# A change to a kernel

A Trainium2 kernel in Tile. Each change is traced through the code before it is run; then its result is given, and at the end why.

## The inputs

From the reference program:

~~~python
D_MODEL = 1024
BATCH = 1
SEQ = 512
DEPTH = 1
HEAD_DIM = 64
N_HEADS_A = 8
N_HEADS_B = 8
DIL_PATTERNS = ((128, 1), (512, 4), (2048, 16))
BAND_BLOCK = 128
ROT_DIM = HEAD_DIM // 4
ROPE_THETA = 500000.0
NSA_GROUPS = 2
NSA_HPG = N_HEADS_B // NSA_GROUPS
CMP_LEN = 32
CMP_STRIDE = 16
CMP_HIDDEN = 4 * HEAD_DIM
SLC_BLOCK = 64
SLC_TOPK = 16
WIN = 512
Q_CHUNK = 128
D_FF = 2816
CONV_W = 3
ALPHA = (2 * DEPTH) ** 0.25
BETA = (8 * DEPTH) ** -0.25
LN_EPS = 1e-5
NEG = -1e30
MIX_WIDTH = (N_HEADS_A + N_HEADS_B) * HEAD_DIM
IN_SPLITS = (N_HEADS_A * HEAD_DIM,) * 3 + (N_HEADS_B * HEAD_DIM,) + (NSA_GROUPS * HEAD_DIM,) * 6 + (N_HEADS_B * 3,)
IN_WIDTH = sum(IN_SPLITS)
kernel_name = 'hybrid_dilated_nsa_convffn'
_first_inputs = setup_inputs
_narrow_inputs = setup_inputs
~~~

The reference program's inputs, by name, type and shape:

~~~text
x: float32 [1, 512, 1024]
c: float32 [1, 1024]
w_ada: float32 [1, 1024, 6144]
b_ada: float32 [1, 6144]
w_in: float32 [1, 1024, 2840]
pe_cmp: float32 [1, 32, 64]
w_ck1: float32 [1, 2048, 256]
w_ck2: float32 [1, 256, 64]
w_cv1: float32 [1, 2048, 256]
w_cv2: float32 [1, 256, 64]
w_o: float32 [1, 1024, 1024]
ln1_g: float32 [1, 1024]
ln1_b: float32 [1, 1024]
w_up: float32 [1, 1024, 5632]
conv_w: float32 [1, 3, 2816]
conv_b: float32 [1, 2816]
w_down: float32 [1, 2816, 1024]
ln2_g: float32 [1, 1024]
ln2_b: float32 [1, 1024]
~~~

## The kernel

This version passes the check below. Parts that the changes do not touch are left out, as marked.

~~~python
import math
from contextlib import ExitStack
import numpy as np
import concourse.bass as bass
import concourse.tile as tile
from concourse import mybir
F32 = mybir.dt.float32
F32R = mybir.dt.float32r
PSUM = bass.MemoryType.PSUM
ALU = mybir.AluOpType
AF = mybir.ActivationFunctionType
S, D, HD, FF = 512, 1024, 64, 2816
NT = S // 128
KD = D // 128
KF = FF // 128
ALPHA = 2.0 ** 0.25
EPS = 1e-5
BIG = 1e30
def in_columns():
# ... lines 20 to 37 stand in the diff
    m['ccol'] = c_(f('c').reshape(KD, 128).T)
    w_ada = f('w_ada')[0].reshape(D, 6, D)
    m['ada_col'] = c_(np.stack([w_ada[:, s].T.reshape(KD, 128, D) for s in (1, 0)], 1))
    m['ada_row'] = c_(np.stack([k_tiles(w_ada[:, s]) for s in (2, 5, 4, 3)], 0))
    b_ada = f('b_ada')[0].reshape(6, KD, 128)
# ... lines 43 to 58 stand in the diff
    m['w_o'] = c_(np.stack([w_o[r] for r in rows_b + rows_a], 0))
    w_up = f('w_up')[0].reshape(KD, 128, 2, KF, 128)
    m['w_up'] = c_(w_up.transpose(3, 2, 1, 0, 4))
    cw = np.concatenate([f('conv_w')[0], f('conv_b')], 0)
    m['conv'] = c_(cw.reshape(4, KF, 128).transpose(2, 1, 0))
    m['w_down'] = c_(k_tiles(f('w_down')[0]))
    for n in ('ln1_g', 'ln1_b', 'ln2_g', 'ln2_b'):
        m[n] = c_(f(n))
    m.update(constants())
    return m
def constants():
    f4 = np.float32
    m = {'ident': np.eye(128, dtype=f4)}
    inv = (1.0 / (np.float32(500000.0) ** (np.arange(0, 16, 2, dtype=f4) / f4(16)))).astype(f4)
    ang = np.arange(S, dtype=f4)[:, None] * inv[None, :]
    cos, sin = np.cos(ang).astype(f4), np.sin(ang).astype(f4)
    cs = np.stack([np.concatenate([cos, cos], 1), np.concatenate([-sin, sin], 1)], 0)
    m['rope'] = np.ascontiguousarray(cs.reshape(2, NT, 128, 16).transpose(2, 0, 1, 3))
    dist = np.arange(128)[:, None] + 384 - np.arange(512)[None, :]
    mult = ((dist >= 0) & (dist <= 128)).astype(int) + ((dist >= 0) & (dist % 4 == 0)) + ((dist >= 0) & (dist % 16 == 0))
    mk = np.full((128, 2, 512), BIG, f4)
    mk[:, 0][mult > 0] = (-np.log(mult[mult > 0].astype(np.float64))).astype(f4)
    mk[:, 1][dist >= 0] = 0.0
    m['masks'] = mk
    t = np.arange(S).reshape(NT, 128).T
# ... lines 84 to 93 stand in the diff
    V, A, P, T = nc.vector, nc.scalar, nc.gpsimd, nc.tensor
    cst = ctx.enter_context(tc.tile_pool(name="cst", bufs=1))
    sb = ctx.enter_context(tc.tile_pool(name="sb", bufs=1))
    ps = ctx.enter_context(tc.tile_pool(name="ps", bufs=2, space=PSUM))
# ... lines 98 to 106 stand in the diff
        return slot('q4', 4, list(shape), dt, name)
    def row4(name):
        return slot('row', 2, [128, 1024], F32, name)
    def wraw(shape=(128, 1024)):
        return slot('wr', 3, list(shape), F32, 'wraw')
    def whl(shape=(128, 1024)):
        return slot('wh', 2, list(shape), F32R, 'whi'), slot('wl', 2, list(shape), F32R, 'wlo')
    def wk(name):
        return slot('wk', 4, [128, 512], F32, name)
    def pk(name):
        return slot('p', 3, [128, 512], F32, name)
    def bank(tag, name=None, shape=(128, 512)):
        return ps.tile(list(shape), F32, name=name or tag, tag=tag)
    def f(x):
        return x.bitcast(F32)
    def load(dst, src):
        nc.sync.dma_start(dst, src)
    def bcast(src_row, n):
        return bass.AP(tensor=src_row.tensor, offset=src_row.offset, ap=[[0, 128], [1, n]])
    def const(name, shape):
        t = cst.tile(list(shape), F32, name=name)
        load(t, a[name])
        return t
    def dump(name, t):
        if name in dbg:
            load(dbg[name], t)
    def split(raw, hi, lo, lo_engine=V):
        A.activation(hi, raw, AF.Copy)
        lo_engine.tensor_sub(lo, raw, f(hi))
    def mm3(o_, sh, sl, mh, ml, start, stop):
        T.matmul(o_, sh, mh, start=start, stop=False)
        T.matmul(o_, sh, ml, start=False, stop=False)
        T.matmul(o_, sl, mh, start=False, stop=stop)
    c1 = [pk('c1') for _ in range(2)]
    for h in range(2):
        load(c1[h][0:1, :], a['crow'][:, 512 * h:512 * h + 512])
    ccol = const('ccol', [128, KD])
    ident = const('ident', [128, 128])
    xt = []
    for t in range(NT):
        xt.append(q4('x'))
        load(xt[t], a['x'][128 * t:128 * t + 128, :])
    bcol = const('b_col', [128, 4, KD])
    nhalf = cst.tile([128, 1], F32, name='nhalf')
    V.memset(nhalf, -0.5)
    ones = cst.tile([128, 128], F32, name='ones')
    V.memset(ones, 1.0)
    crow = row4('crow')
    for h in range(2):
        pr = bank('tr', 'cb')
        T.matmul(pr, ones[0:1, :], c1[h][0:1, :], start=True, stop=True)
# ... lines 158 to 183 stand in the diff
            V.scalar_tensor_tensor(mod[:, s, j:j + 1], part[:, 0:1], part[:, 1:2], bcol[:, s, j:j + 1],
# ... lines 185 to 228 stand in the diff
        eng.tensor_mul(tmp[:, 1, :, :, 0:8], y[:, :, :, 8:16], st[:, :, :, 0:8].to_broadcast([128, 2, n, 8]))
        eng.tensor_mul(tmp[:, 1, :, :, 8:16], y[:, :, :, 0:8], st[:, :, :, 8:16].to_broadcast([128, 2, n, 8]))
        eng.tensor_add(y[:, :, :, 0:16], tmp[:, 0], tmp[:, 1])
    def product(w, ts, banks):
        wh, wl = w
        for t in range(NT):
            tk = slice(128 * t, 128 * t + 128)
            o_ = banks[t // 2][:, 256 * (t % 2):256 * (t % 2) + 256]
            for i, k in enumerate(ts):
                mm3(o_, uh[k][:, tk], ul[k][:, tk], wh[:, i, :], wl[:, i, :],
                    k == 0 and t % 2 == 0, k == KD - 1 and t % 2 == 1)
    def quad(i):
        banks = [bank('acc', 'quad') for _ in range(2)]
        for ts in (range(0, 4), range(4, 8)):
            w = wraw((128, 4, 256))
            load(w, a['w_quad'][i][:, ts[0]:ts[0] + 4, :])
            wh, wl = whl((128, 4, 256))
            split(w, wh, wl, P)
            product((wh, wl), ts, banks)
        return banks
    def evac_quad(banks, n, scale, eng):
        ys = []
        for b in range(2):
            src = banks[b].rearrange("p (t h d) -> p t h d", t=2, d=64)
            y = wk('yq').rearrange("p (t h d) -> p t h d", t=2, d=64)
            if n > 0:
                A.activation(y[:, :, 0:n], src[:, :, 0:n], AF.Copy, scale=-0.125)
            if n < 4:
                A.activation(y[:, :, n:4], src[:, :, n:4], AF.Copy)
            rotate(y, b, eng)
            ys.append(y)
        return ys
    def transposed(ys, p, tag='tr'):
        pt = bank(tag, 'qT')
        for t in range(NT):
            T.transpose(pt[:, 128 * t:128 * t + 128],
                        ys[t // 2][:, t % 2, 2 * p:2 * p + 2, :].rearrange("p h d -> p (h d)"), ident)
        return pt
    def q_stack(pt):
        e, o = t2('qe'), t2('qo')
        A.activation(e[0:64], pt[0:64], AF.Copy)
        A.activation(o[64:128], pt[64:128], AF.Copy)
        V.tensor_sub(e[64:128], pt[0:64], f(e[0:64]))
        V.tensor_sub(o[0:64], pt[64:128], f(o[64:128]))
        return e, o
    def k_stack(pt):
        res = []
        for b in (0, 64):
            c0 = 64 - b
            hh, ll = t2('khh'), t2('kll')
            A.activation(hh[b:b + 64], pt[b:b + 64], AF.Copy)
            A.activation(hh[c0:c0 + 64], pt[b:b + 64], AF.Copy)
            V.tensor_sub(ll[b:b + 64], pt[b:b + 64], f(hh[b:b + 64]))
            V.tensor_copy(ll[c0:c0 + 64], f(ll[b:b + 64]))
# ... lines 283 to 289 stand in the diff
        A.activation(d4[:, :, 0:4:3, :], s4, AF.Copy)
        V.tensor_sub(d4[:, :, 1, :], s4[:, :, 0, :], f(d4[:, :, 0, :]))
        V.tensor_sub(d4[:, :, 2, :], s4[:, :, 1, :], f(d4[:, :, 3, :]))
    def blocks_of(src, pe):
        res = []
        for q in range(4):
            raw = wk('braw')[:, 0:248].rearrange("p (l g n) -> p l g n", l=4, g=2)
            st = bs('bst', F32R, (128, 4, 124))
            for g in range(2):
                for par in range(2):
                    s_ = src[64 * g:64 * g + 64].rearrange("p (n l two) -> p two l n", l=8, two=2)
                    l0 = 4 * q
                    nb = l0 // 8
                    s_ = s_[:, par, l0 % 8:l0 % 8 + 4, nb:nb + 31]
                    pp = pe[64 * g:64 * g + 64].rearrange("p (l two) -> p two l", two=2)[:, par, l0:l0 + 4]
                    V.tensor_add(raw[64 * par:64 * par + 64, :, g, :], s_,
                                 pp.unsqueeze(2).to_broadcast([64, 4, 31]))
            raw2 = raw.rearrange("p l g n -> p l (g n)")
            V.tensor_copy(st[:, :, 0:62], raw2)
            V.tensor_sub(st[:, :, 62:124], raw2, f(st[:, :, 0:62]))
            res.append(st)
        return res
    def hidden(src, pe, w1):
        bl = blocks_of(src, pe)
        acc = bank('acc', 'hid')
        for q in range(4):
            w = wraw((128, 4, 256))
            load(w, a[w1][q])
            wh, wl = whl((128, 4, 256))
            split(w, wh, wl, P)
            for l in range(4):
                st = bl[q][:, l, :]
                T.matmul(acc[0:124, 0:256], st, wh[:, l, :], start=(q == 0 and l == 0), stop=False)
# ... lines 323 to 329 stand in the diff
        A.activation(x_, pt[:, 0:124], AF.Copy)
        z = wk('gz')[:, 0:124]
        V.tensor_mul(z, x_, x_)
        V.tensor_scalar(z, z, 0.044715, 1.0, op0=ALU.mult, op1=ALU.add)
        V.tensor_mul(z, z, x_)
        V.tensor_scalar_max(z, z, -50.0)
        A.activation(z, z, AF.Exp, scale=-2.0 * math.sqrt(2.0 / math.pi))
        V.tensor_scalar_add(z, z, 1.0)
# ... lines 338 to 428 stand in the diff
        V.tensor_tensor(p3, sp3, cmask[:, t, :].unsqueeze(1).to_broadcast([128, 8, 32]), op=ALU.add)
        V.tensor_reduce(m_[:, 0:8], p3, axis=mybir.AxisListType.X, op=ALU.min)
        V.tensor_tensor(p3, p3, m_[:, 0:8].unsqueeze(2).to_broadcast([128, 8, 32]), op=ALU.subtract)
        A.activation(p, p, AF.Exp, scale=-1.0)
        V.tensor_reduce(m_[:, 8:16], p3, axis=mybir.AxisListType.X, op=ALU.add)
        V.reciprocal(m_[:, 16:24], m_[:, 8:16])
        V.scalar_tensor_tensor(m_[:, 24:32], m_[:, 16:24], cvalid[:, t:t + 1], gates[:, t, 0:24:3],
                               op0=ALU.mult, op1=ALU.mult)
        P.tensor_mul(p3, p3, m_[:, 24:32].unsqueeze(2).to_broadcast([128, 8, 32]))
        pt = bank('tr', 'pcT')
# ... lines 439 to 449 stand in the diff
            ph = q4('pTh', F32R, (128, 4, 256))
            pl = q4('pTl', F32R, (128, 4, 256))
            for b in range(2):
                i = 2 * pr + b
                n = 128 * (i + 1)
                sp = bank('s', 'sp')
                qi = q[:, 128 * i:128 * i + 128]
                T.matmul(sp[:, 0:n], qi, hh[:, 0:n], start=True, stop=False)
                T.matmul(sp[:, 0:n], qi, ll[:, 0:n], start=False, stop=True)
                p = pk('p')
                m_ = cst.tile([128, 4], F32, name='sa_', tag='sa_', bufs=8)
                V.tensor_tensor_reduce(p[:, 0:n], sp[:, 0:n], masks[:, mask0 + 512 - n:mask0 + 512], 1.0, 3e38,
                                       op0=ALU.add, op1=ALU.min, accum_out=m_[:, 0:1])
                A.activation(p[:, 0:n], p[:, 0:n], AF.Exp, bias=m_[:, 0:1], scale=-1.0, accum_out=m_[:, 1:2])
                V.reciprocal(m_[:, 2:3], m_[:, 1:2])
                if gate is None:
                    P.tensor_scalar(p[:, 0:n], p[:, 0:n], m_[:, 2:3], 1.0, op0=ALU.mult, op1=ALU.mult)
                else:
                    P.tensor_scalar(p[:, 0:n], p[:, 0:n], m_[:, 2:3], gates[:, i, gate:gate + 1],
                                    op0=ALU.mult, op1=ALU.mult)
                pt = bank('tr', 'pT')
                for j in range(i + 1):
                    T.transpose(pt[:, 128 * j:128 * j + 128], p[:, 128 * j:128 * j + 128], ident)
                pt3 = pt[:, 0:n].rearrange("p (j q) -> p j q", q=128)
                dh = ph[:, 0:i + 1, 128 * b:128 * b + 128]
                A.activation(dh, pt3, AF.Copy)
                V.tensor_sub(pl[:, 0:i + 1, 128 * b:128 * b + 128], pt3, f(dh))
            top = 2 * pr + 1
            for j in range(top + 1):
                o0 = 128 if j == top else 0
                o_ = pv[:, 256 * pr + o0:256 * pr + 256]
# ... lines 481 to 532 stand in the diff
            load(w, a['ada_row'][s, k])
            if k == 0:
# ... lines 535 to 551 stand in the diff
        for h in range(2):
# ... lines 553 to 575 stand in the diff
    for k in range(KD):
        w = wraw()
        load(w, a['w_o'][k])
        P.tensor_mul(w, w, g1)
        tk_ = bs if k < 2 else t2
        hl = [[tk_('woh') for _ in range(2)], [tk_('wol') for _ in range(2)]]
        for h in range(2):
            split(w[:, 512 * h:512 * h + 512], hl[0][h], hl[1][h], V)
        wo.append(hl)
    def row_of(name):
        r = row4(name)
        load(r, bcast(a[name], D))
        return r
    g1r, b1r = row_of('ln1_g'), row_of('ln1_b')
    uh2 = [u2k('u2h') for _ in range(KD)]
    ul2 = [u2k('u2l') for _ in range(KD)]
    x1 = []
    def residual_norm(src, accs_, g_, b_):
        for h in range(2):
            hs = slice(512 * h, 512 * h + 512)
            V.scalar_tensor_tensor(src[:, hs], src[:, hs], ALPHA, accs_[h], op0=ALU.mult, op1=ALU.add)
        ag = stats(src)
        for i in range(len(g_)):
            w = D // len(g_)
            hs = slice(w * i, w * i + w)
            V.scalar_tensor_tensor(src[:, hs], src[:, hs], ag[:, 0:1], g_[i], op0=ALU.subtract, op1=ALU.mult)
            V.scalar_tensor_tensor(src[:, hs], src[:, hs], ag[:, 3:4], b_[i], op0=ALU.mult, op1=ALU.add)
    for t in range(NT):
        ac = [bank('acc' if t % 2 == 0 else 'pv', 'wo') for _ in range(2)]
        tk = slice(128 * t, 128 * t + 128)
# ... lines 606 to 612 left out
        ag = stats(xr)
# ... lines 614 to 617 left out
        for h in range(2):
            pt = bank('tr', 'x1T')
            y = wk('u2y')
            for j in range(4):
                T.transpose(pt[:, 128 * j:128 * j + 128], xh[h][:, 128 * j:128 * j + 128], ident)
            for j in range(4):
                jj = 4 * h + j
                c = slice(128 * j, 128 * j + 128)
                A.activation(y[:, c], pt[:, c], AF.Identity, bias=mod[:, 3, jj:jj + 1], scale=mod[:, 2, jj:jj + 1])
                A.activation(uh2[jj][:, tk], y[:, c], AF.Copy)
                V.tensor_sub(ul2[jj][:, tk], y[:, c], f(uh2[jj][:, tk]))
    dump('x1', x1[3])
    dump('u2', f(uh2[5]))
    conv = const('conv', [128, KF, 4])
    hh_, hl_ = [], []
    def up_weights(fi, gv):
        w = wraw((128, 8, 128))
        load(w, a['w_up'][fi, gv])
        wh, wl = whl((128, 8, 128))
        split(w, wh, wl, V)
        return wh, wl
    def up_mm(ps_, w, c0, c1):
        for k in range(KD):
            mm3(ps_[:, c0:c1], w[0][:, k, :], w[1][:, k, :], uh2[k][:, c0:c1], ul2[k][:, c0:c1],
                k == 0, k == KD - 1)
    def activate(fi, pg, pv):
        c = pk('cv')
        A.activation(c, pg, AF.Identity, bias=conv[:, fi, 3:4], scale=conv[:, fi, 2:3])
        V.scalar_tensor_tensor(c[:, 1:512], pg[:, 0:511], conv[:, fi, 1:2], c[:, 1:512], op0=ALU.mult, op1=ALU.add)
# ... lines 647 to 656 stand in the diff
        pg, pv = bank(tg, 'pg'), bank(tg, 'pvv')
        for ps_, gv in ((pg, 0), (pv, 1)):
            w = up_weights(fi, gv)
            if fi == 0:
                up_mm(ps_, w, 0, 384)
                up_mm(ps_, w, 384, 512)
# ... lines 663 to 674 stand in the diff
    g2r, b2r = halves('ln2_g'), halves('ln2_b')
    dacc = [[bank(tg, 'd') for _ in range(2)] for tg in ('acc', 's', 'pv', 'tr')]
    NL = 4
    def down_weights(k, hi, lo):
        w = wraw()
        load(w, a['w_down'][k])
        P.tensor_mul(w, w, g2)
        return w
    for k in range(KF - NL):
        w = down_weights(k, None, None)
        wh, wl = whl()
        split(w, wh, wl, V)
        for t in range(NT):
            tk = slice(128 * t, 128 * t + 128)
            for h in range(2):
                hs = slice(512 * h, 512 * h + 512)
                mm3(dacc[t][h], hh_[k][:, tk], hl_[k][:, tk], wh[:, hs], wl[:, hs], k == 0, False)
    tail = []
    for k in range(KF - NL, KF):
        w = down_weights(k, None, None)
        hl = [[u2k('dh') for _ in range(2)], [u2k('dl') for _ in range(2)]]
        for h in range(2):
            split(w[:, 512 * h:512 * h + 512], hl[0][h], hl[1][h], V)
        tail.append(hl)
    for t in range(NT):
        tk = slice(128 * t, 128 * t + 128)
# ... lines 701 to 717 left out
~~~

## The check

Each version is built for the chip and then run in the instruction-level simulator with its race detector on. The run must end, and the outputs must be finite and agree with the reference within bounds. A version can fail by a data race, a semaphore race, a deadlock, NaN or inf, wrong values, a read of memory that it has not written, or a refusal by the build. The simulator fills memory that was never written with NaN and refuses most reads of bytes that still belong to an earlier tile. Tile gives a tile its slot at its first write; tiles of one tag take their slots in the order in which the code first writes them, while other ready work may be reordered; a deadlock over slots is found when the kernel is built. The race detector takes semaphore waits and drains, with what follows from them, as order. Queue order serves between TensorE's matmuls and transposes, except in the row-tile case below; on another engine it does not order a compute instruction's write after an earlier compute instruction's read, whatever the distance. It also counts as data races, when nothing orders them, two engines on one PSUM bank and 32-partition quadrant, reads included; two matmuls from different row tiles of one tiling mode into one bank and quadrant; and two Pool instructions in which different Q7 cores both read or both write the same 16 partitions, the cores being counted from each operand's start partition. A wait on an engine's compute instruction covers its earlier compute instructions. Most reads of SBUF or PSUM bytes last written under another tensor's name are refused, padding included.

## Change 1, to the kernel above

~~~diff
--- before.py
+++ after.py
@@ -20,18 +20,19 @@
     qa, ka, va, qb, kc, vc, ksl, vsl, kw, vw, gl = (0, 512, 1024, 1536, 2048, 2176, 2304, 2432, 2560, 2688, 2816)
     def heads(base, *hs):
         return np.concatenate([base + 64 * h + np.arange(64) for h in hs])
-    first = np.concatenate([heads(ksl, 0, 1), heads(kw, 0, 1), heads(qb, 0, 4, 1, 5), heads(vsl, 0, 1), heads(vw, 0, 1)])
-    comp = np.concatenate([heads(kc, 0, 1), heads(vc, 0, 1), gl + np.arange(24)])
-    quads = [heads(qb, 2, 6, 3, 7), heads(va, 0, 1, 2, 3), heads(va, 4, 5, 6, 7)]
+    first = np.concatenate([heads(ksl, 0, 1), heads(kw, 0, 1), heads(qb, 0, 4, 1, 5),
+                            heads(kc, 0, 1), heads(vc, 0, 1), gl + np.arange(24)])
+    quads = [np.concatenate([heads(vsl, 0, 1), heads(vw, 0, 1)]), heads(qb, 2, 6, 3, 7),
+             heads(va, 0, 1, 2, 3), heads(va, 4, 5, 6, 7)]
     quads += [np.concatenate([heads(qa, 2 * j, 2 * j + 1), heads(ka, 2 * j, 2 * j + 1)]) for j in range(4)]
-    return first, comp, quads
+    return first, quads
 def k_tiles(w):
     return w.reshape(-1, 128, w.shape[-1])
 def layout(inp):
     f = lambda n: np.asarray(inp[n])
     c_ = np.ascontiguousarray
     w_in = f('w_in')[0]
-    first, comp, quads = in_columns()
+    first, quads = in_columns()
     m = {}
     m['x'] = c_(f('x')[0])
     m['crow'] = c_(f('c'))
@@ -43,16 +44,17 @@
     m['b_col'] = c_(np.stack([b_ada[s].T for s in (1, 0, 4, 3)], 1))
     m['b_row'] = c_(f('b_ada')[0].reshape(6, D)[[2, 5]])
     m['w_first'] = c_(k_tiles(w_in[:, first]))
-    m['w_comp'] = c_(k_tiles(w_in[:, comp]).transpose(1, 0, 2))
     m['w_quad'] = c_(np.stack([k_tiles(w_in[:, q]).transpose(1, 0, 2) for q in quads], 0))
     pe = f('pe_cmp')[0]
     for n, p_ in (('ck', 'k'), ('cv', 'v')):
         w1 = f('w_' + n + '1')[0].reshape(4, 4, 128, 256)
         m[p_ + '_w1'] = c_(w1.transpose(0, 2, 1, 3))
-    m['pe'] = c_(np.tile(pe.T, (2, 1)))
     w2k = f('w_ck2')[0]
-    m['w2'] = c_(np.concatenate([k_tiles(w).transpose(1, 0, 2).reshape(128, -1)
-                                 for w in (np.concatenate([w2k, w2k], 1), f('w_cv2')[0])], 1))
+    w2 = [k_tiles(w).transpose(1, 0, 2).reshape(128, -1) for w in (np.concatenate([w2k, w2k], 1), f('w_cv2')[0])]
+    fold = np.zeros((128, 62), np.float32)
+    fold[np.arange(62), np.arange(62)] = 1.0
+    fold[62 + np.arange(62), np.arange(62)] = 1.0
+    m['cmp_in'] = c_(np.concatenate(w2 + [np.tile(pe.T, (2, 1)), fold], 1))
     w_o = f('w_o')[0]
     rows_b = [512 + np.concatenate([64 * h + np.arange(64), 64 * (h + 4) + np.arange(64)]) for h in range(4)]
     rows_a = [128 * j + np.arange(128) for j in range(4)]
@@ -84,10 +86,6 @@
     n = np.arange(32)
     m['cmask'] = np.where((16 * n + 31 <= t[:, :, None]) & (n < 31), f4(0.0), f4(BIG)).astype(f4)
     m['cvalid'] = (t >= 31).astype(f4)
-    fold = np.zeros((124, 62), f4)
-    fold[np.arange(62), np.arange(62)] = 1.0
-    fold[62 + np.arange(62), np.arange(62)] = 1.0
-    m['fold'] = fold
     return m
 def body(ctx, tc, nc, a, out, dbg=None):
     dbg = dbg or {}
@@ -98,9 +96,11 @@
     def slot(tag, bufs, shape, dt=F32, name=None):
         return sb.tile(shape, dt, name=name or tag, tag=tag, bufs=bufs)
     def t2(name, dt=F32R, shape=(128, 512)):
-        return slot('t2', 42, list(shape), dt, name)
+        return slot('t2', 26, list(shape), dt, name)
     def bs(name, dt=F32R, shape=(128, 512)):
-        return slot('bs', 10, list(shape), dt, name)
+        return slot('bs', 8, list(shape), dt, name)
+    def to(name, dt=F32R):
+        return slot('o', 16, [128, 512], dt, name)
     def u2k(name, dt=F32R):
         return slot('u2', 16, [128, 512], dt, name)
     def q4(name, dt=F32, shape=(128, 1024)):
@@ -158,26 +158,29 @@
         A.activation(crow[:, 512 * h:512 * h + 512], pr, AF.Silu)
     A.activation(ccol, ccol, AF.Silu)
     def rstd_of(st):
-        ag = cst.tile([128, 4], F32, name='ag', tag='ag', bufs=6)
+        ag = cst.tile([128, 4], F32, name='ag', tag='ag', bufs=4)
         V.bn_aggr(ag[:, 0:2], st)
         V.tensor_scalar_add(ag[:, 2:3], ag[:, 1:2], EPS)
         P.tensor_tensor(ag[:, 3:4], ag[:, 2:3], nhalf, op=ALU.pow)
         return ag
     def stats(src):
-        st = cst.tile([128, 2, 6], F32, name='bn', tag='bn', bufs=6)
+        st = cst.tile([128, 2, 6], F32, name='bn', tag='bn', bufs=4)
         for h in range(2):
             V.bn_stats(st[:, h, :], src[:, 512 * h:512 * h + 512])
         return rstd_of(st)
+    def normalize(dst, src, ag):
+        nb = cst.tile([128, 1], F32, name='nb', tag='nb', bufs=4)
+        V.scalar_tensor_tensor(nb, ag[:, 0:1], -1.0, ag[:, 3:4], op0=ALU.mult, op1=ALU.mult)
+        A.activation(dst, src, AF.Identity, bias=nb, scale=ag[:, 3:4])
     for t in range(NT):
-        ag = stats(xt[t])
-        V.tensor_scalar(xt[t], xt[t], ag[:, 0:1], ag[:, 3:4], op0=ALU.subtract, op1=ALU.mult)
+        normalize(xt[t], xt[t], stats(xt[t]))
     mod = cst.tile([128, 4, KD], F32, name='mod')
     def ada_cols(j):
         for s in range(2):
             part = cst.tile([128, 2], F32, name='part', tag='part', bufs=4)
             for h in range(2):
                 hs = slice(512 * h, 512 * h + 512)
-                w = t2('ada', F32)
+                w = to('ada', F32)
                 load(w, a['ada_col'][j, s][:, hs])
                 V.tensor_tensor_reduce(w, w, crow[:, hs], 1.0, 0.0, op0=ALU.mult, op1=ALU.add,
                                        accum_out=part[:, h:h + 1])
@@ -185,44 +188,55 @@
                                    op0=ALU.add, op1=ALU.add)
         V.tensor_scalar_add(mod[:, 0, j:j + 1], mod[:, 0, j:j + 1], 1.0)
     uh, ul = [], []
-    accs = [[bank(tg, 'first') for _ in range(2)] for tg in ('acc', 's', 'pv')]
+    xT = []
     for j in range(KD):
-        ada_cols(j)
-        w = wraw((128, 768))
-        load(w, a['w_first'][j])
-        wh, wl = whl((128, 768))
-        split(w, wh, wl, P)
         pt = bank('tr', 'xT')
         for t in range(NT):
             T.transpose(pt[:, 128 * t:128 * t + 128], xt[t][:, 128 * j:128 * j + 128], ident)
-        y = t2('xTs', F32)
-        A.activation(y, pt, AF.Copy)
+        xT.append(t2('xTs', F32))
+        if j % 2 == 0:
+            A.activation(xT[j], pt, AF.Copy)
+        else:
+            V.tensor_copy(xT[j], pt)
+    accs = [[bank(tg, 'first') for _ in range(2)] for tg in ('acc', 's')]
+    cacc = [bank('pv', 'comp'), bank('pv', 'comp'), bank('tr', 'comp'), bank('tr', 'comp')]
+    NC1 = 512 + 280
+    for j in range(KD):
+        ada_cols(j)
+        w = wraw((128, NC1))
+        load(w, a['w_first'][j])
+        wh, wl = whl((128, NC1))
+        split(w, wh, wl, P)
+        y = xT[j]
         V.tensor_scalar(y, y, mod[:, 0, j:j + 1], mod[:, 1, j:j + 1], op0=ALU.mult, op1=ALU.add)
         h_, l_ = u2k('uh'), u2k('ul')
         split(y, h_, l_, V)
         uh.append(h_)
         ul.append(l_)
-        for i in range(3):
+        for i in range(2):
             cs = slice(256 * i, 256 * i + 256)
             for t in range(NT):
                 tk = slice(128 * t, 128 * t + 128)
                 o_ = accs[i][t // 2][:, 256 * (t % 2):256 * (t % 2) + 256]
                 mm3(o_, h_[:, tk], l_[:, tk], wh[:, cs], wl[:, cs], j == 0 and t % 2 == 0, j == KD - 1 and t % 2 == 1)
+        for t in range(NT):
+            tk = slice(128 * t, 128 * t + 128)
+            mm3(cacc[t][:, 0:280], h_[:, tk], l_[:, tk], wh[:, 512:], wl[:, 512:], j == 0, j == KD - 1)
     dump('u', f(uh[3]))
     rope = const('rope', [128, 2, NT, 16])
     masks = row4('masks')
     load(masks, a['masks'].rearrange("p a s -> p (a s)"))
     cmask = const('cmask', [128, NT, 32])
     cvalid = const('cvalid', [128, NT])
-    foldm = const('fold', [124, 62])
-    pe = const('pe', [128, 32])
-    w2t = t2('w2', F32)
-    load(w2t[:, 0:384], a['w2'])
-    kw2 = w2t[:, 0:256].rearrange("p (c m) -> p c m", c=2)
-    vw2 = w2t[:, 256:384].rearrange("p (c m) -> p c m", c=2)
+    cin = t2('cin', F32)
+    load(cin[:, 0:478], a['cmp_in'])
+    kw2 = cin[:, 0:256].rearrange("p (c m) -> p c m", c=2)
+    vw2 = cin[:, 256:384].rearrange("p (c m) -> p c m", c=2)
+    pe = cin[:, 384:416]
+    foldm = cin[0:124, 416:478]
     def rotate(y, b, eng):
         n = y.shape[2]
-        tmp = pk('rt')[:, 0:64 * n].rearrange("p (a t h d) -> p a t h d", a=2, t=2, d=16)
+        tmp = wk('rt')[:, 0:64 * n].rearrange("p (a t h d) -> p a t h d", a=2, t=2, d=16)
         ct = rope[:, 0, 2 * b:2 * b + 2, :].unsqueeze(2).to_broadcast([128, 2, n, 16])
         st = rope[:, 1, 2 * b:2 * b + 2, :].unsqueeze(2)
         eng.tensor_mul(tmp[:, 0], y[:, :, :, 0:16], ct)
@@ -283,7 +297,6 @@
             res.append((hh, ll))
         return res
     gates = cst.tile([128, NT, 24], F32, name='gates')
-    vb = []
     def v_split(dst, src, n):
         s4 = src.rearrange("p (n e d) -> p n e d", e=2, d=64)
         d4 = dst.rearrange("p (n s d) -> p n s d", s=4, d=64)
@@ -323,7 +336,7 @@
                 T.matmul(acc[0:124, 0:256], st, wl[:, l, :], start=False, stop=(q == 3 and l == 3))
         hs = wk('hs')
         A.activation(hs[0:124, 0:256], acc[0:124, 0:256], AF.Copy)
-        pt = bank('tr', 'hT')
+        pt = bank('acc', 'hT')
         for c_ in range(2):
             T.matmul(pt[:, 62 * c_:62 * c_ + 62], hs[0:124, 128 * c_:128 * c_ + 128], foldm, start=True, stop=True)
         x_ = wk('gx')[:, 0:124]
@@ -338,91 +351,79 @@
         V.reciprocal(z, z)
         return x_, z
     yk = evac_quad(accs[0], 0, 1.0, V)
-    kb = [k_stack(transposed(yk, p)) for p in range(2)]
     yq = evac_quad(accs[1], 4, -0.125, P)
-    qb = [q_stack(transposed(yq, p)) for p in range(2)]
-    vb = []
-    for b in range(2):
-        v_ = [t2('vb'), t2('vb')]
-        for t in range(2):
-            v_split(v_[t], accs[2][b][:, 256 * t:256 * t + 256], 2)
-        vb += v_
-    cacc = [bank('acc', 'comp'), bank('acc', 'comp'), bank('pv', 'comp'), bank('pv', 'comp')]
-    for k0 in (0, 3, 6):
-        n = min(k0 + 3, KD) - k0
-        w = wraw((128, 3, 280))
-        load(w[:, 0:n, :], a['w_comp'][:, k0:k0 + n, :])
-        wh, wl = whl((128, 3, 280))
-        split(w[:, 0:n, :], wh[:, 0:n, :], wl[:, 0:n, :], P)
-        for t in range(NT):
-            tk = slice(128 * t, 128 * t + 128)
-            for k in range(n):
-                kk = k0 + k
-                mm3(cacc[t][:, 0:280], uh[kk][:, tk], ul[kk][:, tk], wh[:, k, :], wl[:, k, :], kk == 0, kk == KD - 1)
     for t in range(NT):
         V.tensor_scalar_max(gates[:, t, :], cacc[t][:, 256:280], -80.0)
     A.activation(gates, gates, AF.Exp, scale=-1.0)
     V.tensor_scalar_add(gates, gates, 1.0)
     V.reciprocal(gates, gates)
     yc = []
-    for b in range(2):
-        y = wk('yc').rearrange("p (t h d) -> p t h d", t=2, d=64)
+    for b in (1, 0):
+        y = q4('yc', F32, (128, 2, 4, 64))
         for t in range(2):
             A.activation(y[:, t], cacc[2 * b + t][:, 0:256].rearrange("p (h d) -> p h d", d=64), AF.Copy)
         rotate(y[:, :, 0:2, :], b, P)
-        yc.append(y)
-    kc_r, vc_t = bs('kcr', F32), bs('vct', F32)
-    for p, dst in ((0, kc_r), (1, vc_t)):
-        A.activation(dst, transposed(yc, p), AF.Copy)
-    yq = evac_quad(quad(0), 4, -0.125, P)
-    qb += [q_stack(transposed(yq, p)) for p in range(2)]
-    kx, kz = hidden(kc_r, pe, 'k_w1')
-    V.tensor_mul(kz, kz, kx)
-    kcp = bank('tr', 'kcp')
-    for c_ in range(2):
-        T.matmul(kcp[:, 0:62], kw2[:, c_, :], kz[:, 62 * c_:62 * c_ + 62], start=c_ == 0, stop=c_ == 1)
+        yc.insert(0, y)
+    kb = [k_stack(transposed(yk, 0, 'tr'))]
+    qb = [q_stack(transposed(yq, 0, 's'))]
+    kb.append(k_stack(transposed(yk, 1, 'tr')))
+    qb.append(q_stack(transposed(yq, 1, 's')))
+    kc_r, vc_t = [bs('kcr', F32), bs('vct', F32)]
+    A.activation(kc_r, transposed(yc, 0, 'pv'), AF.Copy)
+    A.activation(vc_t, transposed(yc, 1, 'pv'), AF.Copy)
+    vb = []
+    def vb_product():
+        banks = quad(0)
+        for t in range(NT):
+            vb.append(t2('vb'))
+            v_split(vb[t], banks[t // 2][:, 256 * (t % 2):256 * (t % 2) + 256], 2)
     kch = cst.tile([128, 2, 32], F32R, name='kch')
     kcl = cst.tile([128, 2, 32], F32R, name='kcl')
-    V.memset(f(kch), 0.0)
-    V.memset(f(kcl), 0.0)
-    kc3 = kcp[:, 0:62].rearrange("p (g n) -> p g n", g=2)
-    A.activation(kch[:, :, 0:31], kc3, AF.Copy)
-    V.tensor_sub(kcl[:, :, 0:31], kc3, f(kch[:, :, 0:31]))
-    vx, vz = hidden(vc_t, pe, 'v_w1')
-    gd = wk('gd')
-    P.memset(gd, 0.0)
-    gd5 = gd.rearrange("p (c g r n) -> p c g r n", c=2, g=2, r=4)
-    vx4 = vx.rearrange("p (c g n) -> p c g n", c=2, g=2)
-    vz4 = vz.rearrange("p (c g n) -> p c g n", c=2, g=2)
-    for c_ in range(2):
-        for r in range(4):
-            V.tensor_mul(gd5[:, c_, :, r, 0:31], vx4[:, c_], vz4[:, c_])
-    vcp = bank('tr', 'vcp')
-    for g in range(2):
+    def comp_keys(src):
+        kx, kz = hidden(src, pe, 'k_w1')
+        V.tensor_mul(kz, kz, kx)
+        kcp = bank('acc', 'kcp')
         for c_ in range(2):
-            T.matmul(vcp[:, 64 * g:64 * g + 64], gd5[:, c_, g].rearrange("p r n -> p (r n)"), vw2[:, c_, :],
-                     start=c_ == 0, stop=c_ == 1)
-    vpad = [bs('vpad', F32R) for _ in range(2)]
-    for g in range(2):
-        V.memset(f(vpad[g]), 0.0)
-        hi, lo = (0, 64) if g == 0 else (64, 0)
-        for r in range(4):
-            rr = slice(32 * r, 32 * r + 32)
-            A.activation(vpad[g][rr, 128 * r + hi:128 * r + hi + 64], vcp[rr, 64 * g:64 * g + 64], AF.Copy)
-            V.tensor_sub(vpad[g][rr, 128 * r + lo:128 * r + lo + 64], vcp[rr, 64 * g:64 * g + 64],
-                         f(vpad[g][rr, 128 * r + hi:128 * r + hi + 64]))
-    def small(n=8):
-        return cst.tile([128, 32], F32, name='sm_', tag='sm_', bufs=2)
-    pch = [bs('pch') for _ in range(2)]
-    pcl = [bs('pcl') for _ in range(2)]
+            T.matmul(kcp[:, 0:62], kw2[:, c_, :], kz[:, 62 * c_:62 * c_ + 62], start=c_ == 0, stop=c_ == 1)
+        V.memset(f(kch), 0.0)
+        V.memset(f(kcl), 0.0)
+        kc3 = kcp[:, 0:62].rearrange("p (g n) -> p g n", g=2)
+        A.activation(kch[:, :, 0:31], kc3, AF.Copy)
+        V.tensor_sub(kcl[:, :, 0:31], kc3, f(kch[:, :, 0:31]))
+    def comp_values(src):
+        vx, vz = hidden(src, pe, 'v_w1')
+        gd = wk('gd')
+        P.memset(gd, 0.0)
+        gd5 = gd.rearrange("p (c g r n) -> p c g r n", c=2, g=2, r=4)
+        vx4 = vx.rearrange("p (c g n) -> p c g n", c=2, g=2)
+        vz4 = vz.rearrange("p (c g n) -> p c g n", c=2, g=2)
+        for c_ in range(2):
+            for r in range(4):
+                V.tensor_mul(gd5[:, c_, :, r, 0:31], vx4[:, c_], vz4[:, c_])
+        vcp = bank('acc', 'vcp')
+        for g in range(2):
+            for c_ in range(2):
+                T.matmul(vcp[:, 64 * g:64 * g + 64], gd5[:, c_, g].rearrange("p r n -> p (r n)"), vw2[:, c_, :],
+                         start=c_ == 0, stop=c_ == 1)
+        vp = cst.tile([128, 2, 128], F32R, name='vp')
+        for g in range(2):
+            hi, lo = (0, 64) if g == 0 else (64, 0)
+            src = vcp[:, 64 * g:64 * g + 64]
+            A.activation(vp[:, g, hi:hi + 64], src, AF.Copy)
+            V.tensor_sub(vp[:, g, lo:lo + 64], src, f(vp[:, g, hi:hi + 64]))
+        return vp
+    pc = {}
     def cmp_tile(t):
+        if t == 0:
+            pc['h'] = [bs('pch') for _ in range(2)]
+            pc['l'] = [bs('pcl') for _ in range(2)]
         sp = bank('s', 'sc')
         for h in range(8):
             g = h // 4
             q = qb[h % 4][g][:, 128 * t:128 * t + 128]
             T.matmul(sp[:, 32 * h:32 * h + 32], q, kch[:, g, :], start=True, stop=False)
             T.matmul(sp[:, 32 * h:32 * h + 32], q, kcl[:, g, :], start=False, stop=True)
-        m_ = small()
+        m_ = cst.tile([128, 32], F32, name='sm_', tag='sm_', bufs=2)
         p = pk('pc')[:, 0:256]
         p3 = p.rearrange("p (h n) -> p h n", h=8)
         sp3 = sp[:, 0:256].rearrange("p (h n) -> p h n", h=8)
@@ -439,11 +440,9 @@
         for g in range(2):
             T.transpose(pt[:, 128 * g:128 * g + 128], p[:, 128 * g:128 * g + 128], ident)
         for g in range(2):
-            A.activation(pch[g][:, 128 * t:128 * t + 128], pt[:, 128 * g:128 * g + 128], AF.Copy)
-            V.tensor_sub(pcl[g][:, 128 * t:128 * t + 128], pt[:, 128 * g:128 * g + 128],
-                         f(pch[g][:, 128 * t:128 * t + 128]))
-    for t in range(NT):
-        cmp_tile(t)
+            c = slice(128 * t, 128 * t + 128)
+            A.activation(pc['h'][g][:, c], pt[:, 128 * g:128 * g + 128], AF.Copy)
+            V.tensor_sub(pc['l'][g][:, c], pt[:, 128 * g:128 * g + 128], f(pc['h'][g][:, c]))
     def attend(pv, q, kk, vsel, mask0, gate, first, last):
         hh, ll = kk
         for pr in range(2):
@@ -481,52 +480,61 @@
                 T.matmul(o_, vsel(j), ph[:, j, o0:256], start=(first and pr == 0 and j == 0), stop=False)
                 T.matmul(o_, vsel(j), pl[:, j, o0:256], start=False, stop=(last and pr == 1 and j == top))
     oh, ol = [None] * 8, [None] * 8
-    def fold_side(y, pv, e):
-        tmp = wk('ft')
+    ypair = [None] * 8
+    def fold_side(idx, pv, e):
+        if e == 0:
+            ypair[idx] = slot('y', 2, [128, 512], F32, 'y')
+        y = ypair[idx]
+        tmp = pk('ft')
         mn, ot = (0, 64) if e == 0 else (64, 0)
         A.activation(tmp[mn:mn + 64], pv[ot:ot + 64], AF.Copy)
         V.tensor_add(y[mn:mn + 64], pv[mn:mn + 64], tmp[mn:mn + 64])
-    def finish_pair(idx, y):
-        oh[idx], ol[idx] = t2('oh'), t2('ol')
-        V.tensor_copy(oh[idx], y)
-        P.tensor_sub(ol[idx], y, f(oh[idx]))
-    def nsa_pair(h):
-        y = t2('y', F32)
-        for e in range(2):
+        if e == 1:
+            oh[idx], ol[idx] = to('oh'), to('ol')
+            V.tensor_copy(oh[idx], y)
+            P.tensor_sub(ol[idx], y, f(oh[idx]))
+    def nsa(h, e, typ, pv=None):
+        if typ == 0:
             pv = bank('pv', 'pvb')
-            hd = h + 4 * e
-            for typ in range(2):
-                def vsel(j, typ=typ, e=e):
-                    c0 = 256 * typ + 128 * e
-                    return vb[j][:, c0:c0 + 128]
-                attend(pv, qb[h][e], kb[typ][e], vsel, 512, 3 * hd + 1 + typ, typ == 0, False)
-            vp = vpad[e][:, 128 * h:128 * h + 128]
-            T.matmul(pv, vp, pch[e], start=False, stop=False)
-            T.matmul(pv, vp, pcl[e], start=False, stop=True)
-            fold_side(y, pv, e)
-        finish_pair(h, y)
+        def vsel(j):
+            c0 = 256 * typ + 128 * e
+            return vb[j][:, c0:c0 + 128]
+        attend(pv, qb[h][e], kb[typ][e], vsel, 512, 3 * (h + 4 * e) + 1 + typ, typ == 0, False)
+        return pv
+    def nsa_end(h, e, pv):
+        r = slice(32 * h, 32 * h + 32)
+        T.matmul(pv, vpad[r, e, :], pc['h'][e][r], start=False, stop=False)
+        T.matmul(pv, vpad[r, e, :], pc['l'][e][r], start=False, stop=True)
+        fold_side(h, pv, e)
+    def nsa_head(h, e):
+        pv = nsa(h, e, 0)
+        late()
+        nsa(h, e, 1, pv)
+        late()
+        nsa_end(h, e, pv)
     va_t = [[None] * 2 for _ in range(NT)]
     def va_product(half):
-        banks = quad(1 + half)
+        banks = quad(2 + half)
         for t in range(NT):
             va_t[t][half] = t2('va')
             v_split(va_t[t][half], banks[t // 2][:, 256 * (t % 2):256 * (t % 2) + 256], 2)
     qa, ka = {}, {}
+    held = {}
     def a_product(j):
-        ys = evac_quad(quad(3 + j), 2, -0.125, P)
-        qa[j] = q_stack(transposed(ys, 0))
-        ka[j] = k_stack(transposed(ys, 1))
-    def a_pair(j):
-        y = t2('y', F32)
-        for e in range(2):
-            pv = bank('pv', 'pva')
-            def vsel(jj, e=e):
-                c0 = 256 * (j % 2) + 128 * e
-                return va_t[jj][j // 2][:, c0:c0 + 128]
-            attend(pv, qa[j][e], ka[j][e], vsel, 0, None, True, True)
-            fold_side(y, pv, e)
-        finish_pair(4 + j, y)
-    def ada_sum(s):
+        held[j] = evac_quad(quad(4 + j), 2, -0.125, P)
+    def a_stacks(j):
+        ys = held.pop(j)
+        qa[j] = q_stack(transposed(ys, 0, 'acc'))
+        ka[j] = k_stack(transposed(ys, 1, 'acc'))
+    def a_head(j, e):
+        pv = bank('pv', 'pva')
+        def vsel(jj):
+            c0 = 256 * (j % 2) + 128 * e
+            return va_t[jj][j // 2][:, c0:c0 + 128]
+        attend(pv, qa[j][e], ka[j][e], vsel, 0, None, True, True)
+        late()
+        fold_side(4 + j, pv, e)
+    def ada_sum(s, res):
         acc = row4('arow')
         for k in range(KD):
             w = wraw()
@@ -535,17 +543,25 @@
                 V.tensor_scalar(acc, w, ccol[:, 0:1], None, op0=ALU.mult)
             else:
                 V.scalar_tensor_tensor(acc, w, ccol[:, k:k + 1], acc, op0=ALU.mult, op1=ALU.add)
-        return acc
+            if k < KD - 1:
+                yield
+        res.append(acc)
     def ada_late_cols():
         for i, s in ((2, 2), (3, 3)):
-            acc = ada_sum(s)
+            res = []
+            yield from ada_sum(s, res)
+            acc = res[0]
             pr = bank('s', 'gc')
             for j in range(KD):
                 T.matmul(pr[:, j:j + 1], acc[:, 128 * j:128 * j + 128], ones[:, 0:1], start=True, stop=True)
             V.tensor_add(mod[:, i, :], pr[:, 0:KD], bcol[:, i, :])
-        V.tensor_scalar_add(mod[:, 2, :], mod[:, 2, :], 1.0)
-    def ada_row(s):
-        acc = ada_sum(s)
+            if i == 2:
+                V.tensor_scalar_add(mod[:, 2, :], mod[:, 2, :], 1.0)
+            yield
+    def ada_row(s, out_):
+        res = []
+        yield from ada_sum(s, res)
+        acc = res[0]
         b1 = slot('wr', 3, [128, 1024], F32, 'b1')
         load(b1[0:1, :], a['b_row'][s:s + 1, :])
         V.tensor_add(acc[0:1, :], acc[0:1, :], b1[0:1, :])
@@ -553,23 +569,60 @@
             pr = bank('s', 'gr')
             T.matmul(pr, ones, acc[:, 512 * h:512 * h + 512], start=True, stop=True)
             A.activation(acc[:, 512 * h:512 * h + 512], pr, AF.Copy)
-        return acc
-    nsa_pair(0)
+        out_.append(acc)
+        yield
+    g1l, g2l = [], []
+    def late_steps():
+        yield from ada_late_cols()
+        yield from ada_row(0, g1l)
+    steps = late_steps()
+    def late():
+        next(steps, None)
+    vb_product()
+    held['q'] = evac_quad(quad(1), 4, -0.125, P)
+    pv0 = nsa(0, 0, 0)
+    late()
+    comp_keys(kc_r)
+    nsa(0, 0, 1, pv0)
+    late()
+    vpad = comp_values(vc_t)
+    ys = held.pop('q')
+    qb += [q_stack(transposed(ys, p, 'acc')) for p in range(2)]
+    pv1 = nsa(0, 1, 0)
+    late()
     va_product(0)
+    nsa(0, 1, 1, pv1)
+    late()
+    for t in range(NT):
+        cmp_tile(t)
     a_product(0)
-    nsa_pair(1)
-    a_pair(0)
+    nsa_end(0, 0, pv0)
+    nsa_end(0, 1, pv1)
+    nsa_head(1, 0)
     a_product(1)
-    nsa_pair(2)
-    a_pair(1)
+    a_stacks(0)
+    nsa_head(1, 1)
+    a_head(0, 0)
     va_product(1)
+    a_stacks(1)
+    a_head(0, 1)
+    nsa_head(2, 0)
     a_product(2)
-    nsa_pair(3)
-    a_pair(2)
+    nsa_head(2, 1)
+    a_head(1, 0)
     a_product(3)
-    ada_late_cols()
-    g1 = ada_row(0)
-    a_pair(3)
+    a_stacks(2)
+    a_head(1, 1)
+    nsa_head(3, 0)
+    a_stacks(3)
+    nsa_head(3, 1)
+    a_head(2, 0)
+    a_head(2, 1)
+    for _ in steps:
+        pass
+    a_head(3, 0)
+    a_head(3, 1)
+    g1 = g1l[0]
     dump('oh', f(oh[0]))
     dump('oa', f(oh[7]))
     wo = []
@@ -647,10 +700,13 @@
         V.scalar_tensor_tensor(c[:, 2:512], pg[:, 0:510], conv[:, fi, 0:1], c[:, 2:512], op0=ALU.mult, op1=ALU.add)
         A.activation(c, c, AF.Gelu_apprx_tanh)
         V.tensor_mul(c, c, pv)
-        h_, l_ = (bs('hh'), bs('hl')) if fi < 5 else (t2('hh'), t2('hl'))
+        mk = bs if fi < 4 else (t2 if fi < 17 else to)
+        h_, l_ = mk('hh'), mk('hl')
         split(c, h_, l_, P)
         hh_.append(h_)
         hl_.append(l_)
+    def late2(st):
+        next(st, None)
     tags = ['s', 'acc', 'pv']
     for fi in range(KF):
         tg = tags[fi % 3]
@@ -663,12 +719,16 @@
             else:
                 up_mm(ps_, w, 0, 512)
         activate(fi, pg, pv)
+        if fi == 8:
+            steps = ada_row(1, g2l)
+        if fi > 8:
+            late2(steps)
     dump('h', f(hh_[7]))
-    g2 = ada_row(1)
+    g2 = g2l[0]
     def halves(name):
         res = []
         for h in range(2):
-            r = t2(name, F32)
+            r = to(name, F32)
             load(r, bass.AP(tensor=a[name].tensor, offset=a[name].offset + 512 * h, ap=[[0, 128], [1, 512]]))
             res.append(r)
         return res
~~~

### Trace

1. The diff, hunk by hunk.
 - `in_columns`/`layout`: `first` becomes ksl, kw, qb, kc, vc, gl. There are eight quads. `pe`, `w2` and `fold` are packed into `cmp_in`.
 - Helpers: `t2` 42 to 26 slots, `bs` 10 to 8, a new `to` (tag `o`, 16 slots). `wk` stays at 4 and `pk` at 3.
 - `normalize` on ScalarE; `bn` and `ag` 6 to 4; a new `nb`.
 - Projection: all `xT` first, then two `accs` tags (`acc`, `s`) and `cacc` in `pv` and `tr`.
 - `cin` in `t2`; the `rt` scratch moves from `pk` to `wk`.
 - `hidden`: `hT` moves from tag `tr` to `acc`.
 - `comp_keys`/`comp_values`: `kcp` and `vcp` move to `acc`; a compact `vp` of [128, 2, 128].
 - `fold_side`: `ft` moves to `pk`, and there is a `y` tag of 2. `nsa_end` uses K = 32.
 - Attention order: `held` results, `late()` steps. Tail: `to` for the last `hh` tiles and the ln2 halves, `late2`.

2. Host shapes. `first` is 128+128+256+128+128+24 = 792, and `NC1 = 512 + 280` = 792. `cmp_in` is 256+128+32+62 = 478, which matches `load(cin[:, 0:478], ...)`; `pe` is 384:416 and `foldm` 416:478. The quads are indexed 0 (vsl, vw), 1 (qb), 2+half (va), 4+j (qa, ka), in agreement with the list. This closes.

3. SBUF. Large tags before: t2 84, bs 20, u2 32, q4 16, row 8, wr 12, wh 8, wl 8, wk 8, p 6 = 202 KiB. After: t2 52, bs 16, o 32, y 4, the rest unchanged at 98, again 202 KiB = 206,848 bytes. The printed `cst` tiles at 32-byte rounding come to about 5,248 bytes before. The change adds `vp` 1,024 and `nb` 128 and removes fold 256, pe 128, ag 64 and bn 128: +576, so about 5,824. The total is 212,672 against about 208 KiB (the Trainium skill's usable figure on its SBUF page). It fits narrowly on the printed tiles; any tile in left-out lines cannot be counted.

4. PSUM in the projection. Four tags of two slots make eight banks. The `tr` banks of `comp` follow the last `xT` bank, which is evacuated before `cacc[2]` is written. Each `cacc[t]` bank holds one group with `j == 0` as start. In `accs`, t = 0 starts the bank and t = 1 lands on cleared bits, the idiom that the Trainium skill's PSUM page allows for disjoint columns. This closes.

5. `wk` at the first evacuations. `yk` holds two slots, the first `yq` a third, its `rt` the fourth and then frees it, the second `yq` takes it. The last `rt` would be the fifth. Does it lock? The transposes of `yk` go to `tr`. Those banks come free through `gates` and the `yc` activations, which write `q4` and need no `wk`. Both `yk` transposes fit the two `tr` banks, so `yk` is released and `rt` gets its slot. It only waits.

6. `wk` at `comp_keys`. `held['q'] = evac_quad(quad(1), 4, -0.125, P)` leaves two `yq` tiles live. Their only readers are in `qb += [q_stack(transposed(ys, p, 'acc')) for p in range(2)]`, which stands after `vpad = comp_values(vc_t)`. In `hidden`, each `braw` is released after its splits, and `hs` after the fold matmuls. `gx` and `gz` are then written: 2 + 2 = 4 live. `kz` is consumed by the `kcp` matmuls, so both are released. The key branch completes.

7. `wk` at `comp_values`. Before `gd`, the live tiles are again `yq`, `yq`, `gx` (as `vx`) and `gz` (as `vz`): all four slots. Next comes `gd = wk('gd')` with `P.memset(gd, 0.0)`, its first write. This is a fifth tile. Can `gx` or `gz` go first? Their last reader is `V.tensor_mul(gd5[:, c_, :, r, 0:31], vx4[:, c_], vz4[:, c_])`, which writes `gd`, so it needs gd's slot. No.

8. Can the held `yq` pair go first, by moving its transposes ahead as in step 5? They write `bank('acc', 'qT')`. The `acc` sequence in the code is `hid`, `hT`, `vcp`, `qT`, `qT`. Tiles of one tag are first written in code order, so `qT` waits for the first write of `vcp`. That write is `T.matmul(vcp[...], gd5[...], vw2[...])`, which reads `gd`. The circle is `gd` -> a `wk` slot -> the `yq` release -> `qT` -> `vcp` -> `gd`. The second `acc` slot does not help, because the order binds and not the count. In step 5 the waiting transposes used `tr`, with nothing of the blocked chain ahead of them; here they do not.

9. Does anything else free a `wk` slot? Between `held['q']` and `comp_values` the `late()` and `nsa` calls use `wr`, `row`, `s`, `tr`, `pv`, `p`, `q4` and `sa_`. The earlier `yk` and `yq` went with their transposes, and `rt` is freed after each rotation. No further `wk` tile is live to be released. In the old code `q_stack` of that quad ran before `hidden`, so no pair was held across `gd`. The circle stands.

10. `t2` afterwards. At `a_stacks(0)` the live tiles are kb 8, qb 5, vb 4, va 4 plus 6 new = 27 against 26. The last `kll` waits for `nsa_head(1, 1)`, which takes no `t2` and no `acc`, so it frees `qb[1][1]`. At `a_stacks(1)`, 24 + 6 = 30; `nsa_head(2, 0)`, `nsa_head(2, 1)` and then `a_head(1, 0)` free enough, and the last needs only `ka[1][0]`. These only wait.

11. `nsa_end`. `vpad[r, e, :]` and `pc['h'][e][r]` both start at partition 32h with K = 32. The Trainium skill's TensorE page lists 0/32/64/96 as row positions. Rows 32r+n of `vcp` match the transposed head order, and both halves of `vp` are written. Each pair of K = 32 matmuls uses one row tile. No second fault shows here.

12. Late steps. Eight calls finish each `ada_sum`; the leftover loop drains `ada_row(0)` before `g1l[0]`. `late2` runs for fi 9 to 21, 13 calls against 8 needed. This closes.

13. Weighing: step 3 is tight but fits on the printed lines. The slot circle of steps 7 and 8 holds on every schedule, as both tag orders are fixed, and it is met while the kernel is built. The forecast is a deadlock over the `wk` slots at `gd`.

Verdict before the run: it deadlocks (chance of passing: 6 in 100).

### Result

The version deadlocked.

~~~text
DeadlockException: Deadlock detected!
Tile gd_1467 (needed by I-1468, InstMemset from kernel.py::396) is waiting for a slot of tag 'wk' of pool 'sb' (bufs=4); all of that tag's slots are held by gx_1457, gz_1459, yq_1081, yq_1088.
Tile sc_1862 (needed by I-1863, InstMatmult from kernel.py::424) is waiting for a slot of tag 's' of pool 'ps' (bufs=2); all of that tag's slots are held by sc_1794, sc_1828.
Tile whi_1934 (needed by I-1936, InstActivation from kernel.py::134) is waiting for a slot of tag 'wh' of pool 'sb' (bufs=2); all of that tag's slots are held by whi_1591, whi_1645.
Tile wraw_2288 (needed by I-2289, InstDMACopy from kernel.py::123) is waiting for a slot of tag 'wr' of pool 'sb' (bufs=3); all of that tag's slots are held by wraw_1932, wraw_1986, wraw_2234.
If the tiles on a line above must be live at the same time, raise bufs= for their tag or give some of them another tag.
  line 773, in kernel: with tile.TileContext(nc) as tc:
~~~

## Trying a fix

Steps 7 and 8 found it: gd_1467 waits for tag 'wk' (bufs=4), held by gx_1457, gz_1459, yq_1081 and yq_1088. The pair's `qT` transposes must precede `vcp` in tag `acc`, so they move ahead of `comp_values`; the other message lines name slots further along.

~~~diff
--- before.py
+++ after.py
@@ -586,7 +586,7 @@
     nsa(0, 0, 1, pv0)
     late()
-    vpad = comp_values(vc_t)
     ys = held.pop('q')
     qb += [q_stack(transposed(ys, p, 'acc')) for p in range(2)]
+    vpad = comp_values(vc_t)
     pv1 = nsa(0, 1, 0)
     late()
~~~

Both `qT` banks now follow `kcp`, need no `gd`, and release the `yq` pair; `gx`, `gz` and `gd` then take three of four `wk` slots. `t2` holds 21 of 26 there: cin 1, kb 8, qb 8, vb 4. Later, `a_product` beside a held pair waits for a fifth `wk` tile, but its two `acc` banks are evacuated first, so the held transposes can run. The hidden risks are the tight SBUF total and the late `t2` waits. Chance of passing: 82 in 100.

The patched version passed the check.

The pass confirms that the order of these lines closed the `wk` circle. The patched version was not run on a chip. It cures the fault, and the change keeps its held results. What it gives up is the value branch's place ahead of the two `qT` banks in `acc`. In the cause, "must precede `vcp` in tag `acc`" is too strong: it holds only while `qT` stays in `acc` and `gd` in the four `wk` slots. Another tag for `qT`, such as `tr`, is a second place to mend, untested.

## Why change 1 failed

The rule that decides the case comes from the check: tiles of one tag are first written in code order, so a free `acc` bank does not let a later tile pass a blocked one. A held tile therefore keeps its slot while its last reader writes a tile that stands behind the blocked one in its tag. Before the change, `q_stack` of that quad stood ahead of both `hidden` calls, so no `yq` pair was live when `gd` was first written.

On a chip. The build stops while the instructions are being ordered, so no program exists and nothing reaches a chip.

The trace in hindsight. Right outcome by the right cause; steps 6 to 8 decided it. One count in step 10 is short: in code order 8 kb + 4 qb + 4 vb + 8 va + 3 of `qa[0][1]` and `ka[0][1]` = 27 tiles are live at `a_stacks(1)`, so 33 with the six new ones. The 24 holds only after `a_head(0, 1)`, which the code writes after it and the step does not name. That head takes no `t2`, so the step's conclusion stands. The patched version's pass settles the `wk` wait of step 5, the `t2` waits of step 10 and the space of step 3 for the simulator, since the patch only reorders these lines. Step 3 counted the printed tiles and said that any tile in left-out lines could not be counted. No second fault was named, and the run showed none.

To carry over. When a change holds tiles of a small tag across another routine, count that tag's live slots at the routine's fullest point, then check whether the instructions that would release the held tiles need a slot of a tag in which an earlier tile in code order depends on the tile that would wait for the held ones.
